# A change to a kernel

A Trainium2 kernel in raw Bass. Each change is traced through the code before it is run; then its result is given, and at the end why.

## The inputs

From the reference program:

~~~python
D_MODEL = 1024
BATCH = 1
SEQ = 512
DEPTH = 1
HEAD_DIM = 128
HEADS_PER_GROUP = 4
DILATION_GROUPS = ((128, 1), (512, 4), (2048, 16))
N_GROUPS = 3
ATT_WIDTH = HEADS_PER_GROUP * HEAD_DIM
QKV_WIDTH = N_GROUPS * ATT_WIDTH
BAND_BLOCK = 128
LRU_WIDTH = D_MODEL
LRU_BLOCKS = 16
LRU_BLOCK_DIM = LRU_WIDTH // LRU_BLOCKS
CONV_WIDTH = 4
LRU_C = 8.0
N_BRANCHES = 2
NORM_EPS = 1e-6
NEG_INF = -1e30
SPLIT_SIZES = (QKV_WIDTH, QKV_WIDTH, QKV_WIDTH, ATT_WIDTH, LRU_WIDTH, LRU_WIDTH, N_BRANCHES * D_MODEL)
IN_WIDTH = 3 * QKV_WIDTH + ATT_WIDTH + 2 * LRU_WIDTH + N_BRANCHES * D_MODEL
DEPTH_2 = 2
HEAD_DIM_2 = 64
GM_GROUPS = 4
GM_CHUNK = 128
GM_WIDTH = GM_GROUPS * HEAD_DIM_2
DA_HEADS = 4
DA_QK_DIM = HEAD_DIM_2 // 2
DA_V_DIM = HEAD_DIM_2
DA_QK_WIDTH = DA_HEADS * 2 * DA_QK_DIM
DA_WIDTH = DA_HEADS * DA_V_DIM
NSA_HEADS = 8
NSA_KV_GROUPS = 2
NSA_WIDTH = NSA_HEADS * HEAD_DIM_2
NSA_KV_WIDTH = NSA_KV_GROUPS * HEAD_DIM_2
CMP_LEN = 32
CMP_STRIDE = 16
SLC_LEN = 64
def setup_inputs(seed=0):
    out = dict(first_inputs(seed))
    for name, value in second_inputs(seed + 1).items():
        if name != "x":
            out[name + "_2"] = value
    return out
def setup_inputs(seed=0):
    import zlib
    import numpy as np
    out = dict(_drawn_inputs(seed))
    spreads = {}
    factors = {'b_mod': 4.075,
     'g_pre': 3.17,
     'conv_b': 6.705,
     'b_rg': 64.0,
     'b_ig': 52.069,
     'g_post': 3.913,
     'gm_ln_g_2': 8.0,
     'gm_b_s_2': 2.962,
     'da_lambda_2': 8.0,
     'da_sub_g_2': 6.299,
     'nsa_cmp_pe_2': 48.731}
    for name, (base, spread) in spreads.items():
        noise = np.random.default_rng([zlib.crc32(name.encode()), seed]).standard_normal(out[name].shape)
        drawn = base * np.exp(spread * noise) if base else spread * noise
        out[name] = __import__('jax').numpy.asarray(drawn.astype(out[name].dtype))
    for name, factor in factors.items():
        out[name] = (out[name] * factor).astype(out[name].dtype)
    return out
~~~

## The kernel

This version passes the check below. Parts that the changes do not touch are left out, as marked.

~~~python
import math
import numpy as np
import concourse.bass as bass
from concourse import mybir
F32 = mybir.dt.float32
F32R = mybir.dt.float32r
ALU = mybir.AluOpType
ACT = mybir.ActivationFunctionType
AX = mybir.AxisListType.X
NEG = -1.0e30
BIG = 3.0e38
EPS = 1e-6
S = 512
# ... lines 14 to 16 left out
def host_constants():
# ... lines 18 to 21 left out
    c["ones"] = np.ones((128, 128), np.float32)
# ... lines 23 to 65 left out
RES = ["ident", "ones", "bones", "tril", "C", "R64", "ca", "any", "quad"]
# ... lines 67 to 72 left out
    def up(self, key, by=1):
        self.n += by
        self.new[key] = self.n
        return self.sem, by
# ... lines 77 to 84 left out
    def up(self, key, lets=None):
        if lets is not None:
            self.let[lets] = (self.name, key)
        return super().up(key)
    def wait_ge(self, sig, key):
        v = sig.value(key)
        if v > self.seen.get(sig.name, 0):
            self.e.wait_ge(sig.sem, v)
            self.seen[sig.name] = v
class Banks:
    def __init__(self, tiles, old):
        self.t, self.turn, self.held, self.at, self.let = tiles, {}, [None] * 8, {}, old.get("let", {})
    def take(self, key, ring):
        n = self.turn.get(ring, 0)
        self.turn[ring] = n + 1
        i = ring[n % len(ring)]
        before, self.held[i], self.at[key] = self.held[i], key, i
        return self.t[i], self.let.get(before)
    def of(self, key):
        return self.t[self.at[key]]
# ... lines 105 to 213 left out
M_DENSE, M_ROPE, M_SC, M_TR, M_OD, M_HB = (0, 1), (2,), (3, 4), (5,), (6,), (7,)
N_SC, N_TR, N_OC, N_AUX = (2, 3), (4, 5), (6, 7), (7,)
M_FIRST = (0, 1, 3, 4)
O1_ROWS, O2_ROWS = (2, 3, 4, 0), (1, 5, 6, 7)
def build(nc, A, out, old):
# ... lines 219 to 233 left out
    ps = Banks([nc.alloc_psum_tensor(f"bank{i}", [128, 512], F32) for i in range(8)], old)
# ... lines 235 to 246 left out
    ident, ones = cst["ident"], cst["ones"]
    tmp = [sb(f"tmp{i}", 512) for i in range(5)]
# ... lines 249 to 292 left out
    gmb, wsT = here("gmb", 256), here("wsT", 512)
# ... lines 294 to 335 left out
    place_of, prior, holder = {index["wo", 2]: 3, index["wo", 3]: 4}, {}, [None] * 5
# ... lines 337 to 342 left out
        prior[i] = [h for h in reversed(holder[place_of[i]] or [])]
# ... lines 344 to 391 left out
    def act_w(name, ahead=1, last=1):
        for i, h in due("act", name, ahead, last):
# ... lines 394 to 405 left out
            nc.scalar.activation(o, r, ACT.Copy).then_inc(*w_hi.up((i, h)))
# ... lines 407 to 429 left out
    def bank(key, ring):
        t, let = ps.take(key, ring)
        if let is not None:
            pe.wait_ge(engines[let[0]], let[1])
        return t
# ... lines 435 to 468 left out
    def turn(o, i):
        n = i.shape[0]
        return nc.tensor.transpose(o, i, ident[0:n, 0:n])
# ... lines 472 to 510 left out
    def pe_ada(n, ring):
# ... lines 512 to 514 left out
        for i in range(0, wd, 128):
            m = turn(t[:, i:i + 128], ada_acc(n)[:, i:i + 128])
# ... lines 517 to 540 left out
    def pe_sums(st, hv):
        t = bank(("nrm", st, hv), F_AUX)
        pe.wait_ge(dve, ("na", st, 6, hv))
        nc.tensor.matmul(t[:, COLS[hv]], ones, nacc[:, COLS[hv]], start=True, stop=False)
        pe.wait_ge(act, ("sq", st, 7, hv))
        nc.tensor.matmul(t[:, COLS[hv]], ones, sq7[:, COLS[hv]], start=False, stop=True).then_inc(*pe.up(("nrm", st, hv)))
# ... lines 547 to 551 left out
    def act_rstd(st, hv, key, lets, rstd=rstd):
# ... lines 553 to 590 left out
    def act_split(key, c, src, by):
        act.wait_ge(dve, by)
        nc.scalar.activation(a_hi[:, c, :], src, ACT.Copy).then_inc(*act.up(("ah",) + key))
# ... lines 594 to 671 left out
    def pe_vectors(g):
# ... lines 673 to 675 left out
        turn(t[:, 0:n], vs[g][0:n, 0:128]).then_inc(*pe.up(("vec", g)))
# ... lines 677 to 680 left out
    def pe_start():
        pe.wait_ge(ld_res[0], 0)
        for tb in range(4):
            for hf in range(2):
                t = bank(("xt", tb, hf), B_DENSE)
                pe.wait_ge(ld_x[tb], 0)
                for c in range(4):
                    m = turn(t[:, c * 128:c * 128 + 128], xs[tb][:, (hf * 4 + c) * 128:(hf * 4 + c) * 128 + 128])
# ... lines 689 to 691 left out
    def pe_rstd():
        t = bank(("nrm", "b1"), (7,))
        pe.wait_ge(dve, "diag")
        nc.tensor.matmul(t[:, :], ones, nacc[:, :], start=True, stop=True).then_inc(*pe.up(("nrm", "b1")))
# ... lines 696 to 702 left out
    def pe_presum(q):
        pe.wait_ge(dve, ("msum", q))
        nc.tensor.matmul(ps.of(("mt", q))[:, :], ones, msum[q][:, :], start=False, stop=True).then_inc(*pe.up(("mt", q)))
    def pe_norm(st, hv, cs):
        t = bank(("nrm", st, hv), F_AUX) if cs[0] == 0 else ps.of(("nrm", st, hv))
        for c in cs:
            pe.wait_ge(act, ("sqp", st, hv, c))
            nc.tensor.matmul(t[:, COLS[hv]], ones, tmp[c % 4][:, COLS[hv]], start=c == 0, stop=c == NK - 1).then_inc(
# ... lines 711 to 746 left out
    def act_chunk(q):
        for c in (2 * q, 2 * q + 1):
# ... lines 749 to 755 left out
            nc.scalar.activation(h_hi[:, c, :], tmp[c % 4][:, :], ACT.Copy).then_inc(*act.up(("hh", "b1", c)))
# ... lines 757 to 832 left out
    def pool_start():
# ... lines 834 to 839 left out
        for k in range(min(PRESUM), NK):
            v.tensor_scalar(cb[k][:, :], ones, csil[:, k:k + 1], None, ALU.mult).then_inc(
# ... lines 842 to 877 left out
    def act_u(c):
        act.wait_ge(pe, ("U", c))
        act.wait_ge(dve, ("conv", c - 2) if c >= 2 else ("pad", c))
        nc.scalar.activation(upad[c % 2][:, 3:515], ps.of(("U", c))[:, :], ACT.Copy).then_inc(
# ... lines 882 to 1146 left out
    def pe_att(j):
# ... lines 1148 to 1171 left out
        before = None
        for b, n0, n1 in ATT_PARTS:
            t = bank(("at", j, b, n0), A_TR)
            pe.wait_ge(act, ("ae", j, b))
            for i, (_, _, off) in enumerate(blocks(b)[n0:n1]):
                m = turn(t[:, i * 128:i * 128 + 128], Es[b % 2][:, off:off + 128])
# ... lines 1178 to 1193 left out
        for b in range(4):
            m = turn(t[:, b * 128:b * 128 + 128], ot[j % 2][:, b * 128:b * 128 + 128])
# ... lines 1196 to 1199 left out
    def copy_part(e, j, b, n0, n1):
# ... lines 1201 to 1207 left out
        if e is act:
            nc.scalar.activation(tmp[n % 3][:, 0:w], src, ACT.Copy).then_inc(
# ... lines 1210 to 1249 left out
    def act_att(j):
# ... lines 1251 to 1255 left out
        def scaled(b):
# ... lines 1257 to 1261 left out
            nc.scalar.activation(ot[j % 2][:, b * 128:b * 128 + 128], ps.of(("ob", j))[:, b * 128:b * 128 + 128], ACT.Copy,
# ... lines 1263 to 1267 left out
        before = None
# ... lines 1269 to 1319 left out
    def act_attention():
        att = None
        for s, name, j, done in att_sequence():
# ... lines 1323 to 1325 left out
            for m in range(4 if name[0] == "pa" else 2):
# ... lines 1327 to 1331 left out
                if name[0] == "qk" and m == 0:
# ... lines 1333 to 1338 left out
                    nc.scalar.activation(qk2[jh % 2][0][:, g * 512:g * 512 + 512], ps.of(key)[:, :], ACT.Copy).then_inc(
                        *act.up(("q", jh, g), lets=key))
                elif name[0] == "v" and m == 1:
                    act.wait_ge(pe, key)
                    nc.scalar.activation(vg[:, name[2], 2:4, :], ps.of(key)[:, :].rearrange("p (t n) -> p t n", t=2),
                                         ACT.Copy).then_inc(*act.up(name + (1,), lets=key))
# ... lines 1345 to 1432 left out
    def act_wo(c, hv):
# ... lines 1434 to 1438 left out
        nc.scalar.activation(outin[:, c, cols], ps.of(("wo", c, hv))[:, cols], ACT.Copy, scale=gp[:, c:c + 1]).then_inc(
# ... lines 1440 to 1444 left out
    def act_out():
        for c in range(NK):
# ... lines 1447 to 1449 left out
            nc.scalar.activation(h_hi[:, c, :], outin[:, c, :], ACT.Copy).then_inc(*act.up(("hh", "wo", 0, c)))
# ... lines 1451 to 1693 left out
    ld_ws, ld_bs = sig("ws_in"), sig("bs_in")
# ... lines 1695 to 1715 left out
    def act_rope(l, key, p):
# ... lines 1717 to 1719 left out
        nc.scalar.activation(pair(p)[0][:, :], ps.of(key)[:, :], ACT.Copy).then_inc(*act.up(("rq", l, p), lets=key))
# ... lines 1721 to 1740 left out
    def pe_da(l):
        od = [None]
        def step(s):
            if s < 16:
                c, b, par = DA_ITEMS[s]
                w = (b + 1) * 128
                for m in range(2):
                    t = bank(("ds", l, s, m), M_SC)
# ... lines 1749 to 1769 left out
            if 0 <= n < 16:
# ... lines 1771 to 1773 left out
                for i in range(b + 1):
                    m = turn(t[:, i * 128:i * 128 + 128], E5[2 * n % 7][:, i * 128:i * 128 + 128])
                m.then_inc(*pe.up(("dt", l, n)))
            if s in (12, 20):
                c = s // 20
                t = bank(("db", l, c), M_SC[1:] if c else M_ROPE)
# ... lines 1780 to 1787 left out
    def da_copy(e, l, n):
# ... lines 1789 to 1795 left out
        if e is act:
            nc.scalar.activation(pt, src, ACT.Copy).then_inc(*act.up(("dp", l, n), lets=("dt", l, n)))
# ... lines 1798 to 1841 left out
    def act_da(l):
        def first_map(n):
# ... lines 1844 to 1847 left out
            nc.scalar.activation(E0, E0, ACT.Copy, scale=sts[n][:, 2:3]).then_inc(*act.up(("dk", l, n)))
        for s in range(22):
# ... lines 1850 to 1862 left out
            if s in (11, 19):
# ... lines 1864 to 1866 left out
                nc.scalar.activation(o, ps.of(("od", l, c))[:, :], ACT.Copy).then_inc(*act.up(("do", l, c), lets=("od", l, c)))
# ... lines 1868 to 1915 left out
    def act_hidden(l, m):
        t = ps.of(("hb", l, m))
        act.wait_ge(pe, ("hb", l, m))
        nc.scalar.activation(hsum[0:64, :], t[64:128, 0:256], ACT.Copy).then_inc(*act.up(("h1", l, m)))
    def act_hidden_silu(l, m):
        z = gmb[0:64, 0:256]
# ... lines 1922 to 1924 left out
        nc.scalar.activation(z, z, use(ACT.Ln), bias=ones[0:64, 0:1]).then_inc(*act.up(("h4", l, m)))
        act.wait_ge(act, PREV)
        nc.scalar.activation(z, z, use(ACT.Exp), scale=-1.0).then_inc(*act.up(("hs", l, m)))
    def dve_hidden_silu(l, m):
        z = gmb[0:64, 0:256]
# ... lines 1930 to 1935 left out
    def pe_hidden_turn(l, m):
        t = bank(("ht", l, m), N_TR if m else M_ROPE)
        pe.wait_ge(dve, ("h5", l, m))
        for hc in range(2):
            i = turn(t[:, hc * 64:hc * 64 + 64], gmb[0:64, hc * 128:hc * 128 + 128])
        i.then_inc(*pe.up(("ht", l, m)))
    def act_hidden_turn(l, m):
        act.wait_ge(pe, ("ht", l, m))
        nc.scalar.activation(hid[m][:, :], ps.of(("ht", l, m))[:, 0:128], ACT.Copy).then_inc(
# ... lines 1945 to 1954 left out
    def act_kc(l):
        act.wait_ge(pe, ("hk", l))
        nc.scalar.activation(lamt[:, 0:64], ps.of(("hk", l))[:, 0:64], ACT.Copy).then_inc(*act.up(("ka", l), lets=("hk", l)))
# ... lines 1958 to 1996 left out
    def pe_gates(l):
        t = bank(("gt", l), M_ROPE)
        pe.wait_ge(act, ("ng", l))
        for tb in range(4):
            m = turn(t[:, tb * 128:tb * 128 + 128], pair(10)[0][:, tb * 128:tb * 128 + 128])
        m.then_inc(*pe.up(("gt", l)))
    def pe_cs(l, b):
        t = bank(("cs", l, b), (M_SC[0:1], M_TR, N_AUX, N_AUX)[b])
# ... lines 2005 to 2010 left out
    def dve_cm(l, b):
        e3 = EC[:, 0:256].rearrange("p (h c) -> p h c", h=8)
        lC = stl[b % 2][:, 0:8]
        ca = cst["ca"][:, b * 32:b * 32 + 32].unsqueeze(1).to_broadcast((128, 8, 32))
        dve.wait_ge(pe, ("ct", l, b - 1) if b else ("dt", l, 13))
# ... lines 2016 to 2018 left out
        dve.wait_ge(dve, PREV)
        nc.vector.tensor_reduce(lC, e3, AX, ALU.max).then_inc(*dve.up(("cx", l, b)))
        dve.wait_ge(dve, PREV)
        nc.vector.tensor_tensor(e3, e3, lC.unsqueeze(2).to_broadcast((128, 8, 32)), ALU.subtract).then_inc(
            *dve.up(("cd", l, b)))
    def act_ce(l, b):
        act.wait_ge(dve, ("cd", l, b))
        nc.scalar.activation(EC[:, 0:256], EC[:, 0:256], use(ACT.Exp), scale=0.125).then_inc(*act.up(("ce", l, b)))
    def dve_cn(l, b):
        e3 = EC[:, 0:256].rearrange("p (h c) -> p h c", h=8)
        g4 = gates[:, :].rearrange("p (t h r) -> p t h r", t=4, r=3)
        lC = stl[b % 2][:, 0:8]
        dve.wait_ge(act, ("ce", l, b))
        nc.vector.tensor_reduce(lC, e3, AX, ALU.add).then_inc(*dve.up(("cl", l, b)))
        dve.wait_ge(dve, PREV)
        nc.vector.reciprocal(lC, lC).then_inc(*dve.up(("cr", l, b)))
        dve.wait_ge(dve, PREV)
        nc.vector.scalar_tensor_tensor(lC, lC, cst["any"][:, b:b + 1], g4[:, b, :, 0], ALU.mult, ALU.mult).then_inc(
            *dve.up(("cg", l, b)))
        dve.wait_ge(dve, PREV)
        nc.vector.tensor_tensor(e3, e3, lC.unsqueeze(2).to_broadcast((128, 8, 32)), ALU.mult).then_inc(
            *dve.up(("cn", l, b)))
    def act_pc(l, b):
        act.wait_ge(pe, ("ct", l, b))
        if b == 0:
            act.wait_ge(dve, ("rd", l, 9))
            act.wait_ge(dve, ("kc", l, 1))
        nc.scalar.activation(pcT[:, :].rearrange("p (g s) -> p g s", g=2)[:, :, b * 128:b * 128 + 128],
                             ps.of(("ct", l, b))[:, 0:256].rearrange("p (g s) -> p g s", g=2), ACT.Copy).then_inc(
                                 *act.up(("pc", l, b), lets=("ct", l, b)))
    def nsa_E(s, par):
        return (E5[0:6] + exs)[2 * (s % 4) + par]
    def nsa_P(s, par):
        return tmp[3 + 2 * (s % 2) + par]
    EC = E5[6]
    def pe_nsa(l):
        oc = {}
        def compressed(c, start):
            g = c // 2
            pe.wait_ge(dve, ("vb", l))
            pe.wait_ge(act, ("pc", l, 3))
            return nc.tensor.matmul(oc[c][:, :], VB[:, c * 128:c * 128 + 128], pcT[:, g * 512:g * 512 + 512],
                                    start=start, stop=True, skip_group_check=not start)
        def scores(s):
            c, b, br = NSA_ITEMS[s]
            w, g = (b + 1) * 128, c // 2
            pe.wait_ge(dve, ("rd", l, 9))
            pe.wait_ge(cross_in[br], l)
            t = [bank(("ns", l, s, par), N_SC) for par in range(2)]
            for par in range(2):
                r = slice(par * 64, par * 64 + 64)
                k0 = (g ^ par) * 512
                nc.tensor.matmul(t[par][:, 0:w], nq[r, c * 512 + b * 128:c * 512 + b * 128 + 128],
                                 (ks, kw)[br][r, k0:k0 + w], start=True, stop=True).then_inc(
                                     *pe.up(("ns", l, s, par)))
        def turns(n):
            b = NSA_ITEMS[n][1]
            for par in range(2):
                t = bank(("nt", l, n, par), N_TR)
                pe.wait_ge(dve, ("nn", l, n, par))
                for i in range(b + 1):
                    m = turn(t[:, i * 128:i * 128 + 128], nsa_E(n, par)[:, i * 128:i * 128 + 128])
                m.then_inc(*pe.up(("nt", l, n, par)))
        def values(n):
            c, b, br = NSA_ITEMS[n]
            g = c // 2
            if n % 8 == 0:
                oc[c] = bank(("oc", l, c), N_OC[c % 2:c % 2 + 1])
                if c:
                    compressed(c, True)
                else:
                    nc.tensor.matmul(oc[c][:, :], cst["C"][:, 0:128], cst["C"], start=True, stop=True)
            for par in range(2):
                pe.wait_ge(*nsa_copier(l, n, par))
            pe.wait_ge(dve, ("vsw", l, 0))
            pe.wait_ge(act, ("vsw", l, 1))
            for i in range(b + 1):
                v = vsw[:, i * 256 + br * 128 + g * 64:i * 256 + br * 128 + g * 64 + 64]
                for par in range(2):
                    m = nc.tensor.matmul(oc[c][par * 64:par * 64 + 64, b * 128:b * 128 + 128], v,
# ... lines 2099 to 2120 stand in the diff
                pe_cs(l, (s + 2) // 2)
            if s == 5:
                t = bank(("wt", l), N_TR)
                pe.wait_ge(pool, ("tril", l, 3))
# ... lines 2125 to 2137 stand in the diff
                c = s // 16
                bo = bank(("bo", l, c), N_OC[0:1])
                pe.wait_ge(act, ("wt", l))
                for tb in range(4):
                    tb2, i = tb // 2, tb % 2
                    pe.wait_ge(dve, ("gm", l, tb2))
                    for g in (2 * c, 2 * c + 1):
                        m = nc.tensor.matmul(bo[g % 2 * 64:g % 2 * 64 + 64, tb * 128:tb * 128 + 128],
                                             tmp[1 + tb2][:, i * 256 + g * 64:i * 256 + g * 64 + 64],
                                             wsT[:, g * 128:g * 128 + 128], start=True, stop=True)
                m.then_inc(*pe.up(("bo", l, c)))
            yield
    def nsa_copier(l, n, par):
        return (act if par else dve), ("np", l, n, par)
    def nsa_copy(e, l, n):
        if not 0 <= n < 32:
            return
        par = 1 if e is act else 0
        w = (NSA_ITEMS[n][1] + 1) * 128
        e.wait_ge(pe, ("nt", l, n, par))
        if n >= 2:
            e.wait_ge(pe, ("nv", l, n - 2))
        src, pt = ps.of(("nt", l, n, par))[:, 0:w], nsa_P(n, par)[:, 0:w]
        if e is act:
            act.wait_ge(dve, ("rd", l, 9))
            nc.scalar.activation(pt, src, ACT.Copy).then_inc(*act.up(("np", l, n, par), lets=("nt", l, n, par)))
        else:
            nc.vector.tensor_copy(pt, src).then_inc(*dve.up(("np", l, n, par), lets=("nt", l, n, par)))
    def oc_done(l, c):
        return ("oc", l, 0) if c == 0 else ("nv", l, 8 * c + 7)
    OC_STEP = (12, 20, 28, 35)
    def dve_nsa(l):
        def smallest(s):
            c, b, br = NSA_ITEMS[s]
            w = (b + 1) * 128
            for par in range(2):
                st = sts[2 * (s % 8) + par]
                if s >= 4:
                    dve.wait_ge(pe, ("nt", l, s - 4, par))
                dve.wait_ge(pe, ("ns", l, s, par))
                nc.vector.tensor_tensor_reduce(nsa_E(s, par)[:, 0:w], ps.of(("ns", l, s, par))[:, 0:w],
                                               cst["C"][:, 512 - w:512], -NSC, BIG, ALU.add, ALU.min,
                                               st[:, 0:1]).then_inc(*dve.up(("nm", l, s, par), lets=("ns", l, s, par)))
        def norm(n):
            c, b, br = NSA_ITEMS[n]
            w = (b + 1) * 128
            both = small[:, 384 + 8 * (n % 8):392 + 8 * (n % 8)].rearrange("p (a f) -> p a f", a=2)
            dve.wait_ge(act, ("ne", l, n, 1))
            nc.vector.reciprocal(both[:, :, 2:3], both[:, :, 1:2]).then_inc(*dve.up(("nr", l, n)))
            for par in range(2):
                st, q = sts[2 * (n % 8) + par], b * 24 + (2 * c + par) * 3 + 1 + br
                E = nsa_E(n, par)[:, 0:w]
                dve.wait_ge(dve, ("nr", l, n))
# ... lines 2191 to 2199 stand in the diff
                c = s // 16
                dve.wait_ge(pe, ("bo", l, c))
                dve.wait_ge(act, ("gmb", l))
                nc.vector.scalar_tensor_tensor(
                    tmp[c][:, :].rearrange("p (n t) -> p n t", n=4),
                    ps.of(("bo", l, c))[:, :].rearrange("p (n t) -> p n t", n=4), V(f"ln_g{l}", c, 1),
                    gmb[:, c * 128:c * 128 + 128].unsqueeze(1).to_broadcast((128, 4, 128)), ALU.mult,
                    ALU.add).then_inc(*dve.up(("g7", l, c), lets=("bo", l, c)))
            if s in (14, 17):
                c = s // 17
                dve.wait_ge(act, ("gu", l, c))
                dve.wait_ge(dve, PREV)
                nc.vector.tensor_tensor(tmp[c][:, :], tmp[c][:, :], gmu[:, c * 512:c * 512 + 512], ALU.mult).then_inc(
                    *dve.up(("g8", l, c)))
            if s == 0:
                dve_hidden(l, 1)
            if s == 1:
                dve_hidden_silu(l, 1)
            if s == 4:
                dve_vc(l)
            if s in (1, 3, 5):
                dve_cm(l, s // 2 + 1)
            if s in (2, 4, 6):
                dve_cn(l, s // 2)
            if s in OC_STEP:
                c = OC_STEP.index(s)
                dve.wait_ge(act, ("ah", ("m", l), 4 + c))
                nc.vector.tensor_tensor(a_lo[:, 4 + c, :], ps.of(("oc", l, c))[:, :], a_hi[:, 4 + c, :].bitcast(F32),
                                        ALU.subtract).then_inc(*dve.up(("a", ("m", l), 4 + c), lets=("oc", l, c)))
            for tb2, s0 in ((0, 5), (1, 9)):
                v0, m8 = tmp[1 + tb2], stl[tb2][:, 8:16]
                v3 = v0[:, :].rearrange("p (g d) -> p g d", g=8)
                q3 = tmp[0][:, :].rearrange("p (g d) -> p g d", g=8)
                mb = m8.unsqueeze(2).to_broadcast((128, 8, 64))
                if s == s0:
                    dve.wait_ge(act, ("gl", l, tb2))
                    nc.vector.tensor_reduce(m8, v3, AX, ALU.add).then_inc(*dve.up(("g1", l, tb2)))
                    dve.wait_ge(dve, PREV)
                    nc.vector.tensor_scalar(m8, m8, 1.0 / 64, None, ALU.mult).then_inc(*dve.up(("g2", l, tb2)))
                    dve.wait_ge(dve, PREV)
                    nc.vector.tensor_tensor(v3, v3, mb, ALU.subtract).then_inc(*dve.up(("g3", l, tb2)))
                if s == s0 + 2:
                    dve.wait_ge(act, ("g4", l, tb2))
                    nc.vector.tensor_reduce(m8, q3, AX, ALU.add).then_inc(*dve.up(("g5", l, tb2)))
                if s == s0 + 4:
                    dve.wait_ge(act, ("g6", l, tb2))
                    nc.vector.tensor_tensor(v3, v3, mb, ALU.mult).then_inc(*dve.up(("gm", l, tb2)))
            if s in (15, 18):
                c = s // 18
                dve_split((("m", l), c), c, tmp[c][:, :])
# ... lines 2250 to 2255 stand in the diff
                    E, st = nsa_E(s, par)[:, 0:(b + 1) * 128], sts[2 * (s % 8) + par]
# ... lines 2257 to 2268 stand in the diff
            if s == 5:
# ... lines 2270 to 2278 stand in the diff
                nc.scalar.activation(a_hi[:, 4 + c, :], ps.of(("oc", l, c))[:, :], ACT.Copy).then_inc(
                    *act.up(("ah", ("m", l), 4 + c)))
            for tb2, s0 in ((0, 5), (1, 9)):
                v0, m8 = tmp[1 + tb2], stl[tb2][:, 8:16]
                if s == s0 + 1:
                    act.wait_ge(dve, ("g3", l, tb2))
                    if tb2:
                        act.wait_ge(dve, ("g5", l, 0))
                    nc.scalar.activation(tmp[0][:, :], v0[:, :], ACT.Square).then_inc(*act.up(("g4", l, tb2)))
                if s == s0 + 3:
                    act.wait_ge(dve, ("g5", l, tb2))
                    nc.scalar.activation(m8, m8, use(ACT.Ln), scale=1.0 / 64, bias=eps_c).then_inc(*act.up(("gn", l, tb2)))
                    act.wait_ge(act, PREV)
                    nc.scalar.activation(m8, m8, use(ACT.Exp), scale=-0.5).then_inc(*act.up(("g6", l, tb2)))
            if s in (15, 18):
                c = s // 18
                act_split((("m", l), c), c, tmp[c][:, :], ("g8", l, c))
            yield
    def pe_mixer(l):
        st = ("m", l)
        pe_first(st, [((n, l), [(n, l, 0), (n, l, 1)]) for n in ("dq", "dk")], M_FIRST)
        u = unit(("xa", l))
        for m in range(2):
            key = ("xa", l, m)
            dense(("xa", l), [(key, bank(key, M_DENSE))], u, m * 128, H, NK)
        u = unit(("dv", l))
        for m in range(2):
            key = ("dv", l, m)
            natural(("dv", l), key, bank(key, M_DENSE), u, m)
        da = pe_da(l)
        def hook(k):
            if k % 4 == 3:
                next(da, None)
        def one(name, u, m):
            key = name + (m,)
            dense(name, [(key, bank(key, M_DENSE))], u, m * 128, H, NK, hook=hook)
        def compressing(m, hf):
            pe_hidden(l, m, hf)
            next(da, None)
        u = unit(("nq", l, 0))
        one(("nq", l, 0), u, 0)
        one(("nq", l, 0), u, 1)
        compressing(0, 0)
        u = unit(("nq", l, 1))
        one(("nq", l, 1), u, 0)
        one(("nq", l, 1), u, 1)
        compressing(0, 1)
        u = unit(("kk", l))
        one(("kk", l), u, 0)
        one(("kk", l), u, 1)
        compressing(1, 0)
        one(("ng", l), unit(("ng", l)), 0)
        pe_hidden_turn(l, 0)
        compressing(1, 1)
        pe_gates(l)
        pe_kc(l)
        u = unit(("vv", l))
        for m in range(2):
            def vv_hook(i, k):
                if k == NK - 1:
                    next(da, None)
                    if (m, i) == (0, 0):
                        pe_kc_turn(l)
                    if (m, i) == (1, 0):
                        pe_cs(l, 0)
            key = ("vv", l, m)
            natural(("vv", l), key, bank(key, M_DENSE), u, m, vv_hook)
        nsa = pe_nsa(l)
        u = unit(("gv", l))
        for m in range(2):
            key = ("gv", l, m)
            natural(("gv", l), key, bank(key, M_DENSE), u, m, lambda i, k: next(nsa) if k % 4 == 3 else None)
        u = unit(("gu", l))
        for m in range(2):
            key = ("gu", l, m)
            dense(("gu", l), [(key, bank(key, M_DENSE))], u, m * 128, H, NK, hook=lambda j: next(nsa) if j % 2 else None)
        for hf in range(2):
            u = unit(("o1", l, hf))
            for m in range(4):
                c = hf * 4 + m
# ... lines 2359 to 2367 left out
    def act_nat(name, l, dst):
        act.wait_ge(pe, (name, l, 1))
        nc.scalar.activation(dst[:, 512:1024], ps.of((name, l, 1))[:, :], ACT.Copy).then_inc(
# ... lines 2371 to 2375 left out
    def act_xa(l, m):
        key = ("xa", l, m)
        act.wait_ge(pe, key)
        for g in range(2):
            for par in range(2):
                q = m * 512 + g * 256
                fin = (g, par) == (1, 1)
                nc.scalar.activation(xa[par * 64:par * 64 + 64, q:q + 256], ps.of(key)[g * 64:g * 64 + 64, par:512:2],
                                     ACT.Copy).then_inc(*act.up(key if fin else key + (g, par), lets=key if fin else None))
    def act_mixer(l):
# ... lines 2386 to 2424 left out
        nc.scalar.activation(pair(10)[0][:, :], ps.of(("ng", l, 0))[:, :], ACT.Copy).then_inc(
# ... lines 2426 to 2437 left out
        act_ce(l, 0)
# ... lines 2439 to 2594 left out
    def sp_mixer(l):
# ... lines 2596 to 2616 left out
        nc.sync.dma_start(tmp[0][0:1, 0:512], A["gm_b_s_2"][l:l + 1].rearrange("o g t -> o (g t)")).then_inc(*ld_bs.up(l, 16))
# ... lines 2618 to 2625 left out
    def pe_columns(hv):
# ... lines 2627 to 2631 left out
        for tb in (2 * hv, 2 * hv + 1):
            cols = slice(tb * 128, tb * 128 + 128)
            nc.tensor.matmul(t[:, tb:tb + 1], nacc[:, cols], ones[:, 0:1], start=True, stop=False)
            m = nc.tensor.matmul(t[:, tb:tb + 1], sq7[:, cols], ones[:, 0:1], start=False, stop=True)
        m.then_inc(*pe.up(("nrm", "end", hv)))
    def pe_finish(tb, hf, blocks=None):
        key = ("out", tb, hf)
        t = ps.of(key) if blocks == (7,) else bank(key, F_DENSE)
        for c in blocks or range(hf * 4, hf * 4 + 4):
            pe.wait_ge(dve, ("fin", c) if c < 4 else ("fin", tb // 2, c))
            m = turn(t[:, c % 4 * 128:c % 4 * 128 + 128], x[:, c, tb * 128:tb * 128 + 128])
# ... lines 2643 to 2792 left out
~~~

## The check

Each version is built for the chip and then run in the instruction-level simulator with its race detector on. The run must end, and the outputs must be finite and agree with the reference within bounds. A version can fail by a data race, a semaphore race, a deadlock, NaN or inf, wrong values, a read of memory that it has not written, or a refusal by the build. The simulator fills memory that was never written with NaN and refuses most reads of bytes that still belong to an earlier tile.

## Change 1, to the kernel above

~~~diff
--- before.py
+++ after.py
@@ -2099,22 +2099,34 @@
                                          nsa_P(n, par)[:, i * 128:i * 128 + 128], start=False, stop=i == b,
                                          skip_group_check=True)
             m.then_inc(*pe.up(("nv", l, n)))
+        def compressed_turns(b):
+            t = bank(("ct", l, b), N_TR if b else M_SC[1:])
+            pe.wait_ge(dve, ("cn", l, b))
+            for g in range(2):
+                m = turn(t[:, g * 128:g * 128 + 128], EC[:, g * 128:g * 128 + 128])
+            m.then_inc(*pe.up(("ct", l, b)))
+        def bias_rows():
+            t = bank(("bs", l), N_TR)
+            pe.wait_ge(ld_bs, l)
+            for g in range(4):
+                m = nc.tensor.matmul(t[g % 2 * 64:g % 2 * 64 + 64, g // 2 * 128:g // 2 * 128 + 128], ones[0:1, 0:64],
+                                     tmp[0][0:1, g * 128:g * 128 + 128], start=True, stop=True)
+            m.then_inc(*pe.up(("bs", l)))
         for s in range(36):
             if s < 32:
                 scores(s)
+            if s == 3:
+                pe_hidden_turn(l, 1)
+            if s == 4:
+                compressed_turns(1)
+            if s == 6:
+                bias_rows()
             if 0 <= s - 3 < 32:
                 turns(s - 3)
             if 0 <= s - 4:
                 values(s - 4)
-            if s == 2:
-                pe_hidden_turn(l, 1)
-            if s in (1, 3, 5, 7):
-                b = s // 2
-                t = bank(("ct", l, b), N_TR if b else M_SC[1:])
-                pe.wait_ge(dve, ("cn", l, b))
-                for g in range(2):
-                    m = turn(t[:, g * 128:g * 128 + 128], EC[:, g * 128:g * 128 + 128])
-                m.then_inc(*pe.up(("ct", l, b)))
+            if s in (1, 5, 7):
+                compressed_turns(s // 2)
             if s == 4:
                 pe_vc(l)
             if s in (0, 2, 5):
@@ -2125,13 +2137,6 @@
                 for g in range(4):
                     m = turn(t[:, g * 128:g * 128 + 128], tmp[2][:, g * 128:g * 128 + 128])
                 m.then_inc(*pe.up(("wt", l)))
-            if s == 6:
-                t = bank(("bs", l), N_TR)
-                pe.wait_ge(ld_bs, l)
-                for g in range(4):
-                    m = nc.tensor.matmul(t[g % 2 * 64:g % 2 * 64 + 64, g // 2 * 128:g // 2 * 128 + 128], ones[0:1, 0:64],
-                                         tmp[0][0:1, g * 128:g * 128 + 128], start=True, stop=True)
-                m.then_inc(*pe.up(("bs", l)))
             if s == 11:
                 compressed(0, False).then_inc(*pe.up(("oc", l, 0)))
             if s in (14, 16):
@@ -2191,9 +2196,12 @@
                 nc.vector.tensor_scalar(E, E, st[:, 2:3], gates[:, q:q + 1], ALU.mult, ALU.mult).then_inc(
                     *dve.up(("nn", l, n, par)))
         for s in range(36):
+            if s == 3:
+                nsa_copy(dve, l, 0)
             if s < 32:
                 smallest(s)
-            nsa_copy(dve, l, s - 3)
+            if s > 3:
+                nsa_copy(dve, l, s - 3)
             if 0 <= s - 1 < 32:
                 norm(s - 1)
             if s in (14, 16):
@@ -2250,6 +2258,8 @@
             yield
     def act_nsa(l):
         for s in range(36):
+            if s == 2:
+                act_ce(l, 1)
             if s < 32:
                 c, b, br = NSA_ITEMS[s]
                 for par in range(2):
@@ -2257,12 +2267,15 @@
                     act.wait_ge(dve, ("nm", l, s, par))
                     nc.scalar.activation(E, E, use(ACT.Exp), scale=-1.0, bias=st[:, 0:1],
                                          accum_out=st[:, 1:2]).then_inc(*act.up(("ne", l, s, par)))
+            if s == 6:
+                act.wait_ge(pe, ("bs", l))
+                nc.scalar.activation(gmb[:, :], ps.of(("bs", l))[:, 0:256], ACT.Copy).then_inc(*act.up(("gmb", l), lets=("bs", l)))
             nsa_copy(act, l, s - 3)
             if s == 0:
                 act_hidden_silu(l, 1)
             if s == 2:
                 act_hidden_turn(l, 1)
-            if s in (2, 4, 6):
+            if s in (4, 6):
                 act_ce(l, s // 2)
             if s in (1, 3, 5, 7):
                 act_pc(l, s // 2)
@@ -2270,9 +2283,6 @@
                 act.wait_ge(pe, ("wt", l))
                 act.wait_ge(dve, ("vb", l))
                 nc.scalar.activation(wsT[:, :], ps.of(("wt", l))[:, :], ACT.Copy).then_inc(*act.up(("wt", l), lets=("wt", l)))
-            if s == 6:
-                act.wait_ge(pe, ("bs", l))
-                nc.scalar.activation(gmb[:, :], ps.of(("bs", l))[:, 0:256], ACT.Copy).then_inc(*act.up(("gmb", l), lets=("bs", l)))
             if s in OC_STEP:
                 c = OC_STEP.index(s)
                 act.wait_ge(pe, oc_done(l, c))
~~~

### Trace

1. The hunks, in order.
 - PE: `compressed_turns(b)` and `bias_rows()` become helpers. They touch EC, tmp[0], and rings `N_TR` = (4, 5) and `M_SC[1:]` = (4,).
 - PE: `pe_hidden_turn(l, 1)` moves from the end of s=2 to s=3, after `scores(3)`. ct1 moves from late s=3 to s=4, before `turns(1)`. bs moves before `turns(3)` at s=6.
 - DVE: `nsa_copy(dve, l, 0)` goes before `smallest(3)`, bank to tmp[3]. Later copies keep their place.
 - ACT: `act_ce(l, 1)` goes to the head of s=2, on EC. The copy of bs into gmb goes before `nsa_copy(act, l, 3)`.

2. Bank order. The printed takes on `N_TR` were ht, nt00, nt01, ct1, nt10, nt11, nt20, nt21, ct2, wt, nt30, nt31, bs, nt40, nt41, ct3. Now they are ht, nt00, nt01, ct1, nt10, nt11, nt20, nt21, ct2, wt, bs, nt30, nt31, nt40, nt41, ct3. Only bs moves. Taking ht in bank 4, the new banks are: ht 4, nt00 5, nt01 4, ct1 5, nt10 4, nt11 5, nt20 4, nt21 5, ct2 4, wt 5, bs 4, nt30 5, nt31 4, nt40 5, nt41 4, ct3 5. `held[i]` is kept per bank, so a take through another ring also finds the right earlier holder.

3. Can ACT at s=2 block PE before ht? `act_hidden_turn(l, 1)` waits on ht, now behind `scores(3)`. `scores(3)` takes banks 2 and 3, released by nm(2,0) and nm(2,1). DVE issues both at the head of s=2, and they need only ns(2). `pe_cs(2)` stands on PE between them in bank 7, before and after the change. ht waits for h5 from DVE s=1. Bank 4 was held by ct0, released by `act_pc(l, 0)` at ACT s=1; bank 5 by cs1, whose consumer is `dve_cm(l, 1)` at DVE s=1. No printed line closes a cycle.

4. DVE s=2 runs `smallest(2)`, `norm(1)` and `dve_cn(l, 1)`, which waits for ce1. The new ACT s=2 begins with `act.wait_ge(dve, ("cd", l, b))`. cd1 comes from DVE s=1, after `dve.wait_ge(pe, ("ct", l, b - 1) ...)`. Could the earlier Exp overwrite EC while ct0 reads it? DVE's own write already follows ct0, and cd1 follows that write, so the chain orders ACT too. `dve_cn` then waits for ce1 by its own key.

5. PE s=3 is scores(3), ht, nt00, nt01. nt00 waits for nn(0,0) from `norm(0)` at DVE s=1. nt01 reuses bank 4 after ht, whose copy is at ACT s=2, behind ne(2) only. DVE s=3 starts with the copy waiting on nt00. Does nt00 depend on nm(3)? `scores(3)` waits on nm(2), and nt00 on nn(0,0) and bank 5, so DVE may pause there before `smallest(3)`.

6. Does that earlier copy lose a guard on tmp[3]? It has no nv wait for n=0. The old preceding `smallest(3)` gave the PE wait ns(3), but ns(3) is earlier in PE order than nt00, and the copy waits for nt00. The Trainium skill's TensorE page says matmuls start and complete in program order, so nt00 covers at least as much. st and E for s=3 are separate from tmp[3].

7. PE s=4 is scores(4), ct1, nt10, nt11, values(0), `pe_vc`. `scores(4)` wants nm(3), which DVE issues at s=3 after the copy of nt00 and before `dve_cm(l, 2)`. ct1 wants cn1 (DVE s=2) and bank 5 from np(0,0) (head of DVE s=3). Only then must DVE pass `dve_cm(l, 2)`, which waits for ct1. ACT s=3 does ne(3), np(0,1), then `act_pc(l, 1)`, waiting for ct1. nt10 needs np(0,1), already before that wait. nt11 needs the release by `act_pc(l, 1)`. No circle.

8. EC at that point: ct1 reads cn1's bytes; the next write is `dve_cm(l, 2)`, held by ct1. cs2 sits in bank 7 a little longer, but `pe_vc` at s=4 and `pe_cs(3)` at s=5 come after ct1 on PE, so a take of 7 there could wait for `dve_cm(l, 2)` without blocking ct1.

9. Interleaving with gv is the exposed place. ACT step 3 and DVE step 3 now finish only after PE reaches step 4. Between PE steps the gv matmuls run, perhaps with `bank(("gv", l, 1), M_DENSE)` between 3 and 4. If an engine released that bank only after its step 3, there would be a cycle. The lines placing the vv copies and weight splits among the ACT and DVE steps are left out. `values(0)` at PE s=4 already waits for both vsw halves, so those copies sit early, but their exact place is not shown.

10. s=5: nt20 and nt21 follow np(1,0) and np(1,1) of DVE and ACT s=4. ct2 in bank 4 follows np(2,0) at DVE s=5, which for s>3 stands after `smallest(5)`; that needs nt(1) and ns(5), both issued earlier. wt in bank 5 follows np(2,1) at ACT s=5, before ACT waits for wt.

11. s=6: bs in bank 4 waits for pc2, at ACT s=5. nt30 in bank 5 waits for ACT's wt copy at s=5. nt31 in bank 4 waits for the gmb copy. Would ACT wait for nt31 first? The moved block, `act.wait_ge(pe, ("bs", l))` and its copy, now stands ahead of `nsa_copy(act, l, 3)`, so the release comes first. In the old ACT order this would have locked, so the two moves belong together. ACT's ne(6) needs nm(6), fed by scores(6), ahead of bs on PE.

12. gmb: the copy overwrites gmb[0:64], which ht(l,1) read. It waits for bs, later on PE than ht, and ht itself waited for h5. DVE reads gmb at s=14 or 16 behind `dve.wait_ge(act, ("gmb", l))`. tmp[0]: bs still has `pe.wait_ge(ld_bs, l)`, and the Square into tmp[0] at ACT s=6 comes after ACT's wait for bs. The waits before the DMA into tmp[0] are left out.

13. s=7 and on: nt40 follows np(3,0), nt41 follows np(3,1), ct3 in bank 5 follows np(4,0) at DVE s=7 and cn3 of s=6. At s=8 nt50 takes 4 after np(4,1), and nt51 takes 5 after pc3 of ACT s=7. The last turns(31) at s=34 alternates as usual, and DVE `nsa_copy` still runs n=0 once and n=1 to 31 through `s > 3`. No copy is lost or doubled.

14. Weighing. Operands and shapes are unchanged; every key is still signalled once. The riskiest new access is the gmb copy freeing bank 4 for nt31, closed by its place before `nsa_copy(act, l, 3)`. The EC reuse closes at the ct and cd waits. What remains is a possible cycle through unprinted gv, weight or DMA placement, for which no printed line speaks. The forecast is a pass, with a hang as the next candidate.

Verdict before the run: it passes the check (chance of passing: 86 in 100).

### Result

The version passed the check. It also gave the right result on a Trainium2 chip.

## Why change 1 passed

A near version failed with a data race:

~~~text
RaceCondition: Single-core race (core 0)
READ(tmp0_61) without proper synchronization with prior op WRITE(tmp0_61) which is Activation instruction #653, but this READ is only synchronized with Activation instructions through #648.
Prior Instruction I-16375 : ACT Activation out=[dt.float32@tmp0_61_set:[[512, 128], [1, 512]]] in=[dt.float32@tmp1_62_set:[[512, 128], [1, 512]], 0, 1, 0] func=ActivationFunctionType.Square  update:S[act_done]++1
[cut]
~~~

From that version to this one:

~~~diff
--- before.py
+++ after.py
@@ -2120,5 +2120,5 @@
             if s == 4:
                 compressed_turns(1)
-            if s == 7:
+            if s == 6:
                 bias_rows()
             if 0 <= s - 3 < 32:
@@ -2268,4 +2268,7 @@
                     nc.scalar.activation(E, E, use(ACT.Exp), scale=-1.0, bias=st[:, 0:1],
                                          accum_out=st[:, 1:2]).then_inc(*act.up(("ne", l, s, par)))
+            if s == 6:
+                act.wait_ge(pe, ("bs", l))
+                nc.scalar.activation(gmb[:, :], ps.of(("bs", l))[:, 0:256], ACT.Copy).then_inc(*act.up(("gmb", l), lets=("bs", l)))
             nsa_copy(act, l, s - 3)
             if s == 0:
@@ -2281,7 +2284,4 @@
                 act.wait_ge(dve, ("vb", l))
                 nc.scalar.activation(wsT[:, :], ps.of(("wt", l))[:, :], ACT.Copy).then_inc(*act.up(("wt", l), lets=("wt", l)))
-            if s == 7:
-                act.wait_ge(pe, ("bs", l))
-                nc.scalar.activation(gmb[:, :], ps.of(("bs", l))[:, 0:256], ACT.Copy).then_inc(*act.up(("gmb", l), lets=("bs", l)))
             if s in OC_STEP:
                 c = OC_STEP.index(s)
~~~

The place that the near version broke is `tmp[0]`. `sp_mixer` loads the bias row into `tmp[0][0:1, 0:512]`. `bias_rows()` reads it on PE, and ACT later overwrites the whole tile with `nc.scalar.activation(tmp[0][:, :], v0[:, :], ACT.Square)`, first at `s == s0 + 1`, which is s=6 for `(0, 5)`. That Square waits on DVE `g3` and has no wait of its own on the bias matmuls.

What protects the row is `act.wait_ge(pe, ("bs", l))`, issued on ACT at s=6 ahead of the Square. The change moves this block earlier within the same step, and the kernel before it also had it before the Square, so both keep the order.

In the near version `bias_rows()` ran at s=7 and the ACT wait stood at s=7. The first Square then preceded the wait. The message reports a Square, `in` tmp1 and `out` tmp0, as Activation #653, while the READ is synchronized only through #648. It does not name the reader, but the count points to the PE bias matmul. Going back on ACT from the Square #653 stand `act_ce(l, 3)`, the copy of nt31 and the two Exps of s=6, so #648 is the copy of wt at s=5. That copy is the last ACT work PE had waited for before `bias_rows()` at s=7, through the bank of nt31. The differing lines move exactly these reads and ACT's wait on them.

The deciding rule, from the code and the message: an overwrite by one engine must be ordered after another engine's reads by a semaphore wait.

The trace in hindsight. The forecast was right. Step 12 closes the deciding place, with the Square at ACT s=6 coming after ACT's wait for bs. Step 14 instead calls the bank 4 release the riskiest access. Step 11 closes that one soundly, but the near run shows the `tmp[0]` hazard.

Step 5 is false in "behind ne(2) only": at ACT s=2 `act_ce(l, 1)` also precedes the copy of ht, with its wait for cd1. The conclusion stands, since cd1 comes from DVE s=1.

The bank sequence in step 2 and the steps in 13 recount correctly. Step 9 rested on left-out lines for gv, weights and the vv copies; the passing run settles that doubt about a cycle for the simulator, and the chip result was right. Step 12's unprinted DMA waits raised no race in the run.

To carry over. When a read of a reused scratch tile is moved to another pipeline step, find the next writer of that tile on every engine and check that the wait on the reader still stands before it in that engine's order.
